# A change to a kernel

A Trainium2 kernel in raw Bass. Each change is traced through the code before it is run; then its result is given, and at the end why.

## The inputs

From the reference program:

~~~python
D_MODEL = 1024
BATCH = 1
SEQ = 512
DEPTH = 2
DEC_BATCH = 8
DEC_SEQ = 1
PAST_LEN = 2048
PAGE_SIZE = 128
N_A_LAYERS = DEPTH // 2
N_B_LAYERS = DEPTH - N_A_LAYERS
HEAD_DIM = 64
D_MEM = D_MODEL // 4
N_MEM_HEADS = D_MEM // HEAD_DIM
N_MEM_TOK = 256
D_RNN = D_MODEL - D_MEM
N_LRU_BLOCKS = D_RNN // HEAD_DIM
LRU_BLOCK = D_RNN // N_LRU_BLOCKS
CONV_W = 4
LRU_C = 8.0
N_HEADS = D_RNN // HEAD_DIM
N_KV_GROUPS = 4
HEADS_PER_GROUP = N_HEADS // N_KV_GROUPS
CMP_LEN = 32
CMP_STRIDE = 16
CMP_HID = 2 * HEAD_DIM
SEL_LEN = 64
N_SEL = 16
WINDOW = 512
N_BUCKETS = 32
MAX_DISTANCE = 1024
N_GROUPS = 4
EXPERTS_PER_GROUP = 8
N_EXPERTS = N_GROUPS * EXPERTS_PER_GROUP
D_EXPERT = 128
TOP_K_IN_GROUP = 2
ALPHA = (2 * DEPTH) ** 0.25
BETA = (8 * DEPTH) ** -0.25
Q_BLOCK = 128
LN_EPS = 1e-5
NEG = -1e30
FORCE = 1e9
SCALE = HEAD_DIM ** -0.5
D_IN_A = 2 * D_RNN + D_MEM
D_IN_B = N_HEADS * HEAD_DIM + 3 * N_HEADS + D_MEM
D_KV_SHARED = 3 * 2 * N_KV_GROUPS * HEAD_DIM
~~~

The reference program's inputs, by name, type and shape:

~~~text
x_prompt: float32 [1, 512, 1024]
x_sample: float32 [8, 1, 1024]
mem_prompt: float32 [1, 256, 1024]
cache_cmp_kv: float32 [160, 128, 2, 4, 64]
cache_slc_kv: float32 [160, 128, 2, 4, 64]
cache_win_kv: float32 [8, 512, 2, 4, 64]
cache_mem_kv: float32 [2, 8, 256, 2, 4, 64]
state_lru_h: float32 [1, 8, 768]
state_conv: float32 [1, 8, 3, 768]
page_table: int32 [8, 16]
w_in_a: float32 [1, 1024, 1792]
conv_w: float32 [1, 4, 768]
conv_b: float32 [1, 768]
w_rg: float32 [1, 12, 64, 64]
b_rg: float32 [1, 768]
w_ig: float32 [1, 12, 64, 64]
b_ig: float32 [1, 768]
lru_lambda: float32 [1, 768]
w_in_b: float32 [1, 1024, 1060]
w_kv_shared: float32 [1024, 1536]
cmp_pe: float32 [2, 32, 64]
cmp_w1: float32 [2, 2048, 128]
cmp_b1: float32 [2, 128]
cmp_w2: float32 [2, 128, 64]
rel_bias: float32 [32, 12]
w_mem_kv: float32 [2, 1024, 512]
w_out: float32 [2, 1024, 1024]
ln1_g: float32 [2, 1024]
ln1_b: float32 [2, 1024]
ln2_g: float32 [2, 1024]
ln2_b: float32 [2, 1024]
w_router_g: float32 [2, 1024, 4]
b_router_g: float32 [2, 4]
w_router_e: float32 [2, 1024, 32]
b_router_e: float32 [2, 32]
w_exp_gate: float32 [2, 32, 1024, 128]
w_exp_up: float32 [2, 32, 1024, 128]
w_exp_down: float32 [2, 32, 128, 1024]
~~~

## The kernel

This version passes the check below. Parts that the changes do not touch are left out, as marked.

~~~python
import math
from contextlib import ExitStack
import numpy as np
import concourse.bass as bass
from concourse import mybir
F32 = mybir.dt.float32
I32 = mybir.dt.int32
ALU = mybir.AluOpType
ACT = mybir.ActivationFunctionType
AX = mybir.AxisListType
P = 128
D = 1024
# ... lines 13 to 73 left out
def attention_duos():
    duos = [(0, qt, "mem", pair, 0) for qt in range(QT) for pair in range(2)]
    for qt in range(QT):
        duos += [(1, qt, "nsa", pair, hh) for pair in range(2) for hh in range(HPG)]
        duos += [(1, qt, "mem", pair, 0) for pair in range(2)]
    return duos
DUOS = attention_duos()
L_DUOS = [range(0, 8), range(8, len(DUOS))]
NSA_DUOS = [d for d in L_DUOS[1] if DUOS[d][2] == "nsa"]
# ... lines 83 to 86 left out
S_ORDER = [{"nsa": ["slc", "win", "cmp"], "mem": ["mem"]}, {"nsa": ["slc", "cmp", "win"], "mem": ["mem"]}]
E_ORDER = {"nsa": [("slc", 0), ("slc", 1), ("win", 0), ("win", 1), ("cmp", 0), ("cmp", 1)],
           "mem": [("mem", 0), ("mem", 1)]}
T_ORDER = {"nsa": [("slc", 0), ("slc", 1), ("win", 0), ("win", 1), ("cmp", 0)], "mem": [("mem", 0), ("mem", 1)]}
A_ORDER = {"nsa": ["slc", "win", "cmp"], "mem": ["mem"]}
DVE_SCALED = {"nsa": [("slc", 0), ("slc", 1), ("cmp", 0), ("cmp", 1)], "mem": [("mem", 0), ("mem", 1)]}
POOL_SCALED = {"nsa": [("win", 0), ("win", 1)], "mem": []}
B_ORDER = {"nsa": ["slc", "win"], "mem": ["mem"]}
# ... lines 95 to 108 left out
def build(nc, dr):
    ctx = ExitStack()
    with ctx:
# ... lines 112 to 180 left out
        KT_ = {"slc": ar(4160, 2, TOK), "win": ar(5200, 2, TOK)}
        VT_ = {"slc": ar(6240, 5, 256), "win": ar(7520, 5, 256)}
# ... lines 183 to 388 left out
        def duo_nk(d, br):
            layer, qt, kind, pair, hh = DUOS[d]
            return {"cmp": NCP, "mem": MEM}.get(br, (qt + 1) * P)
# ... lines 392 to 394 left out
        def duo_scores(d, br, half):
            layer, qt, kind, pair, hh = DUOS[d]
# ... lines 397 to 400 left out
            if br == "cmp":
                return q, kcT[r0:r0 + 64, pair, :]
            return q, KT_[br][r0:r0 + 64, pair, 0:duo_nk(d, br)]
        def duo_bank(d, br, half):
            if br == "cmp":
                return PS[:, 7, 32 * half:32 * half + NCP]
            return PS[:, {"win": 2}.get(br, 0) + half, 0:duo_nk(d, br)]
        def duo_probs(d, br, half):
            if DUOS[d][0] == 0:
                return P_MEM0[d % 3][:, half, :]
            if br == "cmp":
                return P_CMP[d % 3][:, half, 0:NCP]
            return P_ROWS[d % 3][:, 1 if br == "win" else 0, half, 0:duo_nk(d, br)]
        def duo_turned(d, br, half):
            if DUOS[d][0] == 0:
                return PT_MEM0[:, half, :]
            if br == "cmp":
                return PT_CMP[:, half, :]
            return PT_ROWS[:, 1 if br == "win" else 0, half, :]
        def duo_value(d, br, half, kt):
            layer, qt, kind, pair, hh = DUOS[d]
# ... lines 422 to 424 left out
            if br == "cmp":
                return vcp[0:NCP, a:a + 64]
            return VT_[br][:, kt, a:a + 64]
        def duo_head(d, half):
            layer, qt, kind, pair, hh = DUOS[d]
            return (2 * pair + half) * HPG + hh
        def duo_col(d, br, half):
            return half if br == "mem" else 3 * half + ("cmp", "slc", "win").index(br)
        def duo_out(d):
            return PS[:, 6, 0:128]
        def page_fill(eng, buf, kind, b, js, free, n, landed):
            rows = buf.rearrange("p (j x) -> p j x", j=PAGES)
            for at in range(0, len(js), 8):
# ... lines 438 to 440 left out
                for j, pg in zip(part, pgs):
                    eng.dma_start(rows[:, j], dr[kind][bass.ds(pg, 1)].rearrange("o p j -> (o p) j")).then_inc(landed, 16)
# ... lines 443 to 466 left out
        def _(sp):
# ... lines 468 to 493 left out
            def mem_fills(layer, ns=range(4)):
                for n in ns:
                    kind, b0 = "kkvv"[n], 4 * (n % 2)
                    f = 4 * layer + n
                    at_least(sp, kv_used, f - 1 if n >= 2 else 0)
                    sp.dma_start(mem_half[layer][f % 2], dr["mem" + kind][layer, b0:b0 + 4].rearrange("b p x -> p b x")
# ... lines 500 to 571 left out
        def _(pool):
# ... lines 573 to 654 left out
            for i, br in enumerate(("slc", "win")):
# ... lines 656 to 658 left out
            for i, d in enumerate(NSA_DUOS):
                pool.wait_ge(coefs_ready, i + 1)
                for half in range(2):
                    c, v = duo_col(d, "win", half), duo_probs(d, "win", half)
# ... lines 663 to 669 left out
        def _(pe):
# ... lines 671 to 789 left out
                f = 4 * layer
                pe.wait_ge(dm_pt, 1 + layer)
                for b in range(B):
                    if b % 4 == 0:
                        fill_landed(pe, f + 2 + b // 4)
                    for kt in range(2):
                        for pair in range(2):
                            n = b * 4 + pair * 2
                            mm = pe.matmul(PS[:, 7, 384 + n:384 + n + 2],
                                           mem_half[layer][b // 4][:, b % 4, kt * 256 + pair * P:kt * 256 + pair * P + P],
                                           PTM[layer][:, kt, n:n + 2], start=(n == 0 and kt == 0),
                                           stop=(b == 7 and kt == 1), skip_group_check=True)
                    if b % 4 == 3:
                        mm.then_inc(kv_used, 1)
            pe.wait_ge(bd_in, 16)
            pe.wait_ge(cmp_out, 16)
            for n in range(14):
                fm_unit(C_INA + n, X, both)
                if 2 <= n < 8:
                    gates_of(n - 2)
                if n == 9:
                    pe.wait_ge(gate_sig, 12)
                    sample_scores(0)
                if n == 10:
                    sample_turn(0)
                if n == 12:
                    sample_values(0)
            def duo_s(d, br, half):
                if d >= 1 and DUOS[d - 1][2] == "mem":
                    pe.wait_ge(exp_done, count_all(E_ORDER, d - 1))
                elif d >= 1:
                    held = {"mem": ("slc", half), "cmp": ("cmp", 1)}.get(br, (br, half))
                    pe.wait_ge(max_done, count_through(E_ORDER, d - 1, held))
                q, k = duo_scores(d, br, half)
                if br == "cmp" and half == 0:
                    pe.wait_ge(s_done[1], count_through(S_ORDER[1], d, "cmp"))
                pe.matmul(duo_bank(d, br, half), q, k, start=True, stop=True).then_inc(s_done[half], 1)
            def duo_t(d, br, half):
                if br == "win":
                    pe.wait_ge(win_scaled, count_through(POOL_SCALED, d, (br, half)))
                else:
                    pe.wait_ge(scaled, count_through(DVE_SCALED, d, (br, half)))
                if half == 0:
                    at_least(pe, pt_act, count_through(A_ORDER, d, br) - 1)
                else:
                    at_least(pe, pt_dve, count_through(B_ORDER, d, br) - 1)
                for i, (a, n) in enumerate(duo_tiles(d, br)):
                    mm = pe.transpose(PS[0:n, 4 + half, a:a + P], duo_probs(d, br, half)[:, a:a + n], ident[:])
                if br == "cmp":
                    pe.wait_ge(scaled, count_through(DVE_SCALED, d, ("cmp", 1)))
                    mm = pe.transpose(PS[0:NCP, 4, P:2 * P], duo_probs(d, br, 1), ident[:])
                mm.then_inc(pt_ready, 1)
            def duo_v(d, br, first=False, last=False):
                pe.wait_ge(pt_act, count_through(A_ORDER, d, br))
                if br != "cmp":
                    pe.wait_ge(pt_dve, count_through(B_ORDER, d, br))
                if first:
                    at_least(pe, o_moved, d)
                tiles = duo_tiles(d, br)
                for kt, (a, n) in enumerate(tiles):
                    for half in range(2):
                        r0 = 64 * half
                        mm = pe.matmul(duo_out(d)[r0:r0 + 64], duo_value(d, br, half, kt),
                                       duo_turned(d, br, half)[0:n, a:a + P], start=(first and kt == 0),
                                       stop=(last and kt == len(tiles) - 1))
                if last:
                    mm.then_inc(v_done, 1)
            def duo_step(d, ds, event):
                old, new = d - 2, d + 1
                olds = DUOS[old][2] if old in ds else None
                news = DUOS[new][2] if new in ds else None
                if olds:
                    br = "slc" if olds == "nsa" else "mem"
                    duo_t(old, br, 0)
                    if event:
                        at_least(pe, ev_done, sum(v < d for v in EVENT_DUO))
                    duo_t(old, br, 1)
                if news == "mem":
                    duo_s(new, "mem", 0)
                    duo_s(new, "mem", 1)
# ... lines 870 to 886 stand in the diff
                    duo_v(old, "cmp", last=True)
                if event and d in EVENT_DUO:
                    event(EVENT_DUO.index(d))
            def prompt_attention(layer, event=None):
                ds = L_DUOS[layer]
                for d in range(ds.start - 1, ds.stop + 2):
                    duo_step(d, ds, event)
            def norm(n):
                pe.wait_ge(*((acc_done, 2 * NRT * (n // 2 + 1)) if n % 2 else (lin_dve, KT * (n // 2 + 1))))
                for hf, (a, m) in enumerate(both):
                    for k in range(KT):
                        mm = pe.matmul(PS[:, 4 + hf, 0:m], onesD[:], R[:, k, a:a + m], start=(k == 0), stop=(k == 7))
                    mm.then_inc(mu_ready, 1)
                for hf, (a, m) in enumerate(both):
                    pe.wait_ge(sqr_ready, 2 * n + hf + 1)
                    for k in range(KT):
                        mm = pe.matmul(PS[:, 6 + hf, 0:m], onesD[:], MIX[:, k, a:a + m], start=(k == 0), stop=(k == 7))
                    mm.then_inc(var_ready, 1)
            def moe(layer):
                s0 = SUPERS * layer
                def weights(t, part):
                    home, landed, nth = pair_home(layer, t, part)
                    pe.wait_ge(landed, (16 if SEQ[t] < STATIC else 32) * nth)
                    return home
                def gate_up(t, part):
                    if part == 0:
                        at_least(pe, hid_done, s0 + t - 1)
                    w = weights(t, part)
                    for k in range(4):
                        for side in range(2):
                            r0 = SLOT * side
                            mm = pe.matmul(PS[r0:r0 + SLOT, t % 2, 0:2 * P], XT[t % 2][:, 4 * part + k, r0:r0 + SLOT],
                                           w[:, side, k * 256:k * 256 + 256],
                                           start=(part == 0 and k == 0), stop=(part == 1 and k == 3))
                            if k == 3:
                                mm.then_inc(mw_used, 1)
                def turn_hidden(t):
                    pe.wait_ge(hid_done, s0 + t + 1)
                    pe.transpose(PS[:, 2 + t % 2, 0:P], hidm[t % 2], ident[:]).then_inc(ht_ready, 1)
                def down(t):
                    w = weights(t, 2)
                    pe.wait_ge(ht_moved, s0 + t + 1)
                    at_least(pe, y_act, s0 + t)
                    at_least(pe, y_dve, s0 + t)
                    for h in range(2):
                        for side in range(2):
                            r0 = SLOT * side
                            mm = pe.matmul(PS[r0:r0 + SLOT, 6 + h, :], hidT[t % 2][:, r0:r0 + SLOT],
                                           w[:, side, h * 512:h * 512 + 512], start=True, stop=True)
                            if h == 1:
                                mm.then_inc(mw_used, 1)
                def turn_rows(t):
                    pe.wait_ge(xg_land[t % NXG], 16 * (len(range(t % NXG, SUPERS, NXG)) * layer + t // NXG + 1))
                    at_least(pe, xt_act, s0 + t)
                    at_least(pe, xt_dve, s0 + t)
                    for k in range(KT):
                        mm = pe.transpose(PS[:, 4 + k // 4, (k % 4) * P:(k % 4) * P + P],
                                          xg[t % NXG][:, k * P:k * P + P], ident[:])
                    mm.then_inc(xt_ready, 1)
                pe.wait_ge(x_ready, KT * (2 * layer + 1))
                for rt in range(NRT):
                    for k in range(KT):
                        mm = pe.matmul(PS[0:RT, 4, rt * 36:rt * 36 + 36], X[:, k, rt * RT:rt * RT + RT],
                                       wr[:, layer, k, :], start=(k == 0), stop=(k == KT - 1))
                mm.then_inc(lg_ready, 1)
                for n in range(2 * NRT + 1):
                    if n == 2 * NRT:
                        pe.wait_ge(rk_in, 16 * (1 + layer))
                        pe.wait_ge(og_ready, 1 + layer)
                        ranks = PS[:, 5, 0:EXPERTS * (NRT + 1)].rearrange("p (t e) -> p t e", e=EXPERTS)
                        ones = onesD[0:RT, :]
                        pe.matmul(ranks, ones, OEX[0:RT, 0:NRT + 1], start=True, stop=False)
                        for d in range(2, NRT + 1):
                            pe.matmul(ranks[:, d:], ones, OEX[0:RT, 1:NRT + 2 - d], start=False, stop=False)
                        pe.matmul(ranks, RK[0:RT, RK_UP:RK_UP + P], OEX[0:RT, 1:], start=False, stop=True
                                  ).then_inc(rank_ready, 1)
                        break
                    at_least(pe, xs_moved, 2 * NRT * layer + n - 3)
                    rt, h = divmod(n, 2)
                    for k in range(4):
# ... lines 967 to 1044 left out
            for u in range(21):
# ... lines 1046 to 1092 left out
                if u == 17:
# ... lines 1094 to 1096 left out
                    own_scores("win", 0)
# ... lines 1098 to 1111 left out
            def event(k):
# ... lines 1113 to 1138 left out
                elif what[0] == "recent":
# ... lines 1140 to 1142 left out
                    for s in range(2):
# ... lines 1144 to 1150 left out
                        mm = pe.matmul(PS[0:32, 5, 256 * s:256 * s + 256], OWNT[:, 128 + 32 * i:160 + 32 * i],
                                       VT_["win"][:, QT, :], start=False, stop=True)
# ... lines 1153 to 1177 left out
        def _(act):
# ... lines 1179 to 1257 left out
            def duo_turned_act(d, br):
                act.wait_ge(pt_ready, count_through(T_ORDER, d, (br, 0)))
                at_least(act, v_done, d)
                if br == "cmp":
# ... lines 1262 to 1265 left out
            def duo_move(d):
                layer, qt, kind, pair, hh = DUOS[d]
                act.wait_ge(v_done, d + 1)
                m = 6 + pair if kind == "mem" else pair * HPG + hh
                move(MIX[:, m, qt * P:qt * P + P], duo_out(d)).then_inc(o_moved, 1)
            def prompt_attention(layer, spread_factors=None):
                ds = L_DUOS[layer]
                for d in range(ds.start, ds.stop + 3):
                    kind = DUOS[d][2] if d in ds else None
# ... lines 1275 to 1277 left out
                    if kind:
                        duo_exp(d, *E_ORDER[kind][0])
# ... lines 1280 to 1283 left out
                    if kind:
                        duo_exp(d, *E_ORDER[kind][1])
                    if kind == "nsa":
                        duo_exp(d, "win", 0)
                    if olds == "nsa":
                        duo_turned_act(d - 2, "win")
                    if kind == "nsa":
                        duo_exp(d, "win", 1)
                        duo_exp(d, "cmp", 0)
                    if olds == "nsa":
                        duo_turned_act(d - 2, "cmp")
                    if kind == "nsa":
                        duo_exp(d, "cmp", 1)
# ... lines 1297 to 1344 left out
            for u in range(21):
# ... lines 1346 to 1360 left out
                else:
                    br, n = ("win", c - C_KVW) if c < C_KVS else ("slc", c - C_KVS)
# ... lines 1363 to 1407 left out
        def _(dve):
# ... lines 1409 to 1496 left out
                link(dve.memset(z, 0.0))
                for h2 in range(2):
                    r0 = 64 * h2
                    for pair in range(2):
                        v = z[r0:r0 + 64].rearrange("p (b x) -> p b x", x=68)
                        ins = dve.tensor_copy(v[:, :, pair * 34 + h2:pair * 34 + h2 + 1],
                                              q[r0:r0 + 64, pair, T:TOK].rearrange("p (b o) -> p b o", o=1))
                return ins
            def sample_max(layer):
                dve.wait_ge(kv_used, 4 * layer + 2)
                dve.tensor_reduce(st[0:MROWS, 0:1], PS[0:MROWS, 7, 0:MEM], AX.X, ALU.max, negate=True
                                  ).then_inc(dm_max, 1)
            def sample_probs(layer):
                L = LM[layer][0:MROWS]
                dve.wait_ge(dm_exp, 1 + layer)
                link(dve.reciprocal(st[0:MROWS, 2:3], st[0:MROWS, 1:2]))
                dve.tensor_scalar(L, L, st[0:MROWS, 2:3], None, ALU.mult).then_inc(dm_p, 1)
            def sample_turned(layer):
                dve.wait_ge(dm_t, 1 + layer)
                dve.tensor_copy(PTM[layer], PS[:, 7, MEM:MEM + 64].rearrange("p (t x) -> p t x", t=2)
                                ).then_inc(dm_pt, 1)
            def sample_out(layer):
                dve.wait_ge(kv_used, 4 * layer + 4)
                for h2 in range(2):
                    r0 = 64 * h2
                    v = PS[r0:r0 + 64, 7, 384:384 + MROWS].rearrange("p (b a x) -> p a b x", a=2, x=2)
                    ins = dve.tensor_copy(MIX[r0:r0 + 64, 6:8, T:TOK], v[:, :, :, h2])
                ins.then_inc(dm_out, 1)
            def duo_max(d, br, half):
                layer, qt, kind, pair, hh = DUOS[d]
                if br == "mem":
                    if half == 0:
                        dve.wait_ge(s_done[0], count_through(S_ORDER[0], d, br))
                        dve.wait_ge(s_done[1], count_through(S_ORDER[1], d, br))
                        dve.tensor_reduce(jst[:, d % 4, 0, 0:2], PS[:, 0:2, 0:MEM], AX.X, ALU.max, negate=True
                                          ).then_inc(max_done, 2)
                    return
                dve.wait_ge(s_done[half], count_through(S_ORDER[half], d, br))
                if br == "cmp" and half == 1:
                    dve.wait_ge(s_done[0], count_through(S_ORDER[0], d, br))
                if d - 3 >= L_DUOS[layer].start:
                    if DUOS[d - 3][2] == "mem":
                        dve.wait_ge(pt_ready, count_all(T_ORDER, d - 3))
                    else:
                        dve.wait_ge(pt_ready, count_through(T_ORDER, d - 3, (br, 0 if br == "cmp" else half)))
                nk, h, c = duo_nk(d, br), duo_head(d, half), duo_col(d, br, half)
                bias = cmpB[:, 8 * (QT - 1 - qt):8 * (QT - 1 - qt) + NCP, h] if br == "cmp" else TH[:, h, T - nk:T]
                dve.tensor_tensor_reduce(out=duo_probs(d, br, half), in0=duo_bank(d, br, half), in1=bias, scale=1.0,
                                         scalar=3.0e38, op0=ALU.add, op1=ALU.min, accum_out=jst[:, d % 4, 0, c:c + 1]
                                         ).then_inc(max_done, 1)
            def duo_coef(d):
                layer, qt, kind, pair, hh = DUOS[d]
                dve.wait_ge(exp_done, count_all(E_ORDER, d))
                if kind == "mem":
                    link(dve.reciprocal(jst[:, d % 4, 2, 0:2], jst[:, d % 4, 1, 0:2]))
                    return
                link(dve.reciprocal(jst[:, d % 4, 1, :], jst[:, d % 4, 1, :]))
                h = duo_head(d, 0)
                coef = jst[:, d % 4, 2, :].rearrange("p (a b) -> p a b", a=2)
                if qt == 0:
                    link(dve.tensor_scalar(jst[:, d % 4, 1, 0:6:3], jst[:, d % 4, 1, 0:6:3], pcol("valid", 0), None,
                                           ALU.mult))
                dve.tensor_tensor(coef, jst[:, d % 4, 1, :].rearrange("p (a b) -> p a b", a=2),
                                  spread(gates[:, qt, 3 * h:3 * h + 3], 0, 9, 2), ALU.mult).then_inc(coefs_ready, 1)
                dve.wait_ge(coefs_ready, NSA_DUOS.index(d) + 1)
            def duo_scale(d, br, half):
                c = duo_col(d, br, half)
                v = duo_probs(d, br, half)
                dve.tensor_scalar(v, v, jst[:, d % 4, 2, c:c + 1], None, ALU.mult).then_inc(scaled, 1)
            def duo_turned_dve(d, br):
                dve.wait_ge(pt_ready, count_through(T_ORDER, d, (br, 1)))
                at_least(dve, v_done, d)
                nk = duo_nk(d, br)
                dve.tensor_copy(duo_turned(d, br, 1)[:, 0:nk], PS[:, 5, 0:nk]).then_inc(pt_dve, 1)
            def prompt_attention(layer, event=None):
                ds = L_DUOS[layer]
                for d in range(ds.start, ds.stop + 2):
                    kind = DUOS[d][2] if d in ds else None
                    mids = DUOS[d - 1][2] if d - 1 in ds else None
                    olds = DUOS[d - 2][2] if d - 2 in ds else None
# ... lines 1577 to 1582 stand in the diff
                    if mids:
                        duo_coef(d - 1)
                        duo_scale(d - 1, *E_ORDER[mids][0])
                        duo_scale(d - 1, *E_ORDER[mids][1])
                    if placed:
# ... lines 1588 to 1602 stand in the diff
            def out_units(c0):
                for m in range(KT):
                    dve.wait_ge(w_used, c0 + m + 1)
                    bank = lin_bank(c0 + m)
                    dve.scalar_tensor_tensor(out=halves(R[:, m, :]), in0=halves(X[:, m, :]), scalar=ALPHA,
                                             in1=PS[:, bank:bank + 2, 0:HALF], op0=ALU.mult, op1=ALU.add
                                             ).then_inc(lin_dve, 1)
            def norm(n):
                for hf, (a, m) in enumerate(both):
                    dve.wait_ge(mu_ready, 2 * n + hf + 1)
                    dve.tensor_tensor(R[:, :, a:a + m], R[:, :, a:a + m], bcast(PS[:, 4 + hf, 0:m], 0, KT),
                                      ALU.subtract).then_inc(xm_ready, 1)
                for hf, (a, m) in enumerate(both):
                    dve.wait_ge(var_ready, 2 * n + hf + 1)
                    dve.tensor_scalar(rs[:, a:a + m], PS[:, 6 + hf, 0:m], EPS, None, ALU.add).then_inc(ve_ready, 1)
                dve.wait_ge(xm_ready, 2 * n + 2)
                for hf, (a, m) in enumerate(both):
                    dve.wait_ge(std_ready, 2 * n + hf + 1)
                    link(dve.reciprocal(rs[:, a:a + m], rs[:, a:a + m]))
                    dve.tensor_tensor(R[:, :, a:a + m], R[:, :, a:a + m], bcast(rs[:, a:a + m], 0, KT),
                                      ALU.mult).then_inc(nrm_ready, 1)
            def router(layer):
                rampg = bcast(rowc[0:RT, 2 * NSB:2 * NSB + EGRP], 0, NRT)
                ramp8 = bcast(rowc[0:RT, 2 * NSB + EGRP:ROWC], 0, NRT)
                dve.wait_ge(lg_ready, 1 + layer)
                lg = LG[0:RT]
                sc = [SC[0:RT, i, :] for i in range(12)]
                og, tg, le, o1, o2, t8 = OG[0:RT], TG[0:RT], LE[0:RT], O1[0:RT], O2[0:RT], T8[0:RT]
                link(dve.tensor_tensor(lg, PS[0:RT, 4, 0:NRT * 36].rearrange("p (t x) -> p t x", t=NRT),
                                       bcast(rb[0:RT, layer, :], 0, NRT), ALU.add))
                def top(vals, width, ramp, onehot, tmp, mx, mr):
                    link(dve.tensor_reduce(mx, vals, AX.X, ALU.max))
                    link(dve.tensor_tensor(tmp, vals, bcast(mx, 1, width), ALU.is_equal))
                    link(dve.tensor_tensor(tmp, tmp, ramp, ALU.mult))
                    link(dve.tensor_reduce(mr, tmp, AX.X, ALU.max))
                    link(dve.tensor_tensor(onehot, tmp, bcast(mr, 1, width), ALU.is_equal))
                top(lg[:, :, 0:EGRP], EGRP, rampg, og, tg, sc[0], sc[1])
                dve.memset(OEX[0:RT, 0], 0.0)
                dve.memset(OEX[0:RT, NRT + 1], 0.0)
                dve.tensor_tensor(tg, lg[:, :, 0:EGRP], bcast(sc[0], 1, EGRP), ALU.subtract)
                lex = lg[:, :, EGRP:36].rearrange("p t (g e) -> p t g e", g=EGRP)
                m1 = M1[0:RT]
                link(dve.tensor_tensor(m1, lex, bcast(og, 2, EPG), ALU.mult))
                link(dve.tensor_reduce(le, m1.rearrange("p t g e -> p t e g"), AX.X, ALU.add))
                top(le, EPG, ramp8, o1, t8, sc[2], sc[1])
                link(dve.scalar_tensor_tensor(out=le, in0=o1, scalar=NEG, in1=le, op0=ALU.mult, op1=ALU.add))
                top(le, EPG, ramp8, o2, t8, sc[5], sc[1])
                o12 = O12[0:RT]
                for i, o in enumerate((o1, o2)):
                    ins = dve.tensor_tensor(o12[:, i].rearrange("p t (g e) -> p t g e", g=EGRP), bcast(og, 2, EPG),
                                            bcast(o, 1, EGRP), ALU.mult)
                link(ins)
                dve.tensor_tensor(OEX[0:RT, 1:NRT + 1], o12[:, 0], o12[:, 1], ALU.add).then_inc(og_ready, 1)
                dve.tensor_tensor(sc[3], sc[5], sc[2], ALU.subtract).then_inc(rmax_ready, 1)
                dve.wait_ge(rk_in, 16 * (1 + layer))
                val = RK[0:RT, RK_VAL:RK_VAL + 6 * NRT].rearrange("p (i v) -> p i v", v=3)
                dve.wait_ge(rexp_ready, 1 + layer)
                link(dve.tensor_reduce(sc[6], tg, AX.X, ALU.add))
                link(dve.tensor_scalar(sc[8], sc[4], 1.0, None, ALU.add))
                link(dve.tensor_tensor(sc[7], sc[6], sc[8], ALU.mult))
                link(dve.reciprocal(val[:, 0:NRT, 0], sc[7]))
                link(dve.tensor_tensor(val[:, NRT:, 0], val[:, 0:NRT, 0], sc[4], ALU.mult))
                dve.wait_ge(rank_ready, 1 + layer)
                cnt, nov, cum, delta = [CNT[:, i, :] for i in range(4)]
                ranks = PS[0:RT, 5, 0:EXPERTS * NRT].rearrange("p (t e) -> p t e", e=EXPERTS)
                link(dve.tensor_scalar(cnt, PS[:, 5, EXPERTS * NRT:EXPERTS * (NRT + 1)], float(D), None, ALU.mult))
                link(dve.tensor_tensor(N8, bcast(cnt, 1, 8), bcast(RK[:, RK_TH:RK_TH + 8], 0, EXPERTS), ALU.is_gt))
                link(dve.tensor_reduce(nov, N8, AX.X, ALU.add))
                link(dve.tensor_tensor_scan(cum, RK[:, RK_ONE:RK_ONE + EXPERTS], nov, 0.0, ALU.mult, ALU.add))
                link(dve.tensor_tensor(delta, cum, nov, ALU.subtract))
                link(dve.scalar_tensor_tensor(out=delta, in0=delta, scalar=float(SLOT),
                                              in1=RK[:, RK_DC:RK_DC + EXPERTS], op0=ALU.mult, op1=ALU.add))
                sm = SM[0:RT]
                link(dve.scalar_tensor_tensor(out=sm, in0=ranks, scalar=float(SLOT) / D, in1=bcast(delta[0:RT], 0, NRT),
                                              op0=ALU.is_ge, op1=ALU.mult))
                link(dve.scalar_tensor_tensor(out=sm, in0=ranks, scalar=float(D), in1=sm, op0=ALU.mult, op1=ALU.add))
                link(dve.tensor_tensor(sm, sm, bcast(RK[0:RT, RK_E64:RK_E64 + EXPERTS], 0, NRT), ALU.add))
                p12, sl = P12[0:RT], SL[0:RT]
                link(dve.tensor_tensor(p12, bcast(sm, 0, 2), o12, ALU.mult))
                link(dve.tensor_reduce(sl[:, 0, :].rearrange("p (k t) -> p k t", k=2), p12, AX.X, ALU.add))
# ... lines 1683 to 1796 left out
            for br in ("slc", "win"):
# ... lines 1798 to 1960 left out
def kernel(**inputs):
# ... lines 1962 to 2077 left out
    dr = {k: nc.dram_tensor(k, list(v.shape), mybir.dt.from_np(v.dtype), kind="ExternalInput").ap()
          for k, v in dram.items()}
    dr.update({k: nc.dram_tensor(k, s, F32, kind="ExternalOutput").ap() for k, s in outs.items()})
    dr.update({k: nc.dram_tensor(k, s, F32, kind="Internal").ap() for k, s in scratch.items()})
# ... lines 2082 to 2097 left out
    slc, win = rows
# ... lines 2099 to 2101 left out
    s_win = np.concatenate([o["o_winold"].reshape(B, T - 1, 2, GRP, HD), win[T:, None]], axis=1)
    s_conv = np.concatenate([state[:, 1:], xr[3:, None]], axis=1)
    leaves = (y[None, :T], y[T:, None], cmp_[None, :T], slc[None, :T], win[None, :T], mem, h[None, :1],
              xr[None, None, :3], cmp_[T:, None], slc[T:, None], s_win, h[None, 1:], s_conv[None])
    return tuple(f(a) for a in leaves)
~~~

## The check

Each version is built for the chip and then run in the instruction-level simulator with its race detector on. The run must end, and the outputs must be finite and agree with the reference within bounds. A version can fail by a data race, a semaphore race, a deadlock, NaN or inf, wrong values, a read of memory that it has not written, or a refusal by the build. The simulator fills memory that was never written with NaN and refuses most reads of bytes that still belong to an earlier tile.

## Change 1, to the kernel above

~~~diff
--- before.py
+++ after.py
@@ -870,17 +870,16 @@
                 elif news:
                     duo_s(new, "slc", 0)
                     duo_s(new, "slc", 1)
+                    duo_s(new, "win", 0)
+                    duo_s(new, "cmp", 1)
+                    duo_s(new, "win", 1)
+                    duo_s(new, "cmp", 0)
                 if olds == "nsa":
                     duo_t(old, "win", 0)
                     duo_t(old, "win", 1)
                     duo_v(old, "slc", first=True)
                 elif olds:
                     duo_v(old, "mem", first=True, last=True)
-                if news == "nsa":
-                    duo_s(new, "win", 0)
-                    duo_s(new, "cmp", 1)
-                    duo_s(new, "win", 1)
-                    duo_s(new, "cmp", 0)
                 if olds == "nsa":
                     duo_t(old, "cmp", 0)
                     duo_v(old, "win")
@@ -1577,6 +1576,11 @@
                     if kind:
                         duo_max(d, *E_ORDER[kind][0])
                         duo_max(d, *E_ORDER[kind][1])
+                    if kind == "nsa":
+                        duo_max(d, "win", 0)
+                        duo_max(d, "win", 1)
+                        duo_max(d, "cmp", 0)
+                        duo_max(d, "cmp", 1)
                     placed = event and d - 1 in EVENT_DUO
                     if olds and not placed:
                         duo_turned_dve(d - 2, B_ORDER[olds][0])
@@ -1588,15 +1592,8 @@
                         event(EVENT_DUO.index(d - 1))
                     if olds and placed:
                         duo_turned_dve(d - 2, B_ORDER[olds][0])
-                    if kind == "nsa":
-                        duo_max(d, "win", 0)
                     if olds == "nsa":
                         duo_turned_dve(d - 2, "win")
-                    if kind == "nsa":
-                        duo_max(d, "win", 1)
-                    if kind == "nsa":
-                        duo_max(d, "cmp", 0)
-                        duo_max(d, "cmp", 1)
                     if mids == "nsa":
                         duo_scale(d - 1, "cmp", 0)
                         duo_scale(d - 1, "cmp", 1)
~~~

### Trace

1. Hunks. PE `duo_step`: the four scores `duo_s(new, "win"/"cmp")` (banks 2, 3, 7; `s_done`) move ahead of `duo_t(old, "win")` and `duo_v(old, "slc")`. DVE first hunk: `duo_max(d, ...)` for win 0, win 1, cmp 0, cmp 1 now comes right after slc (reads banks 2, 3, 7; writes `duo_probs`, `jst[:, d % 4, 0]`; `max_done`). DVE second hunk: the old win and cmp maxima are deleted around `duo_turned_dve(d - 2, "win")`. No tile, shape or operand changes.

2. Do the counts still mean the same? `E_ORDER["nsa"]` is slc0, slc1, win0, win1, cmp0, cmp1, and the new DVE order is exactly that. `S_ORDER[0]` is slc, win, cmp; PE half 0 issues slc, win, cmp. `S_ORDER[1]` is slc, cmp, win; PE half 1 issues slc, cmp, win. `T_ORDER`, `A_ORDER` and `B_ORDER` emissions keep their relative order. Each move carries its waits inside the helper.

3. Score banks: may PE overwrite unread scores? At step d, new=d+1 waits on `max_done` through d's (win,0), (win,1), and for cmp through (cmp,1). Bank 7 is rewritten only after both cmp maxima of d. If d is mem, `exp_done` through all of d holds; ACT issues that after the exps of the preceding nsa duos, each exp needing its maximum. Bank 7 inside one duo: cmp0 is written last on half 0, max (cmp,0) waits `s_done[0]` through cmp, and PE writes land in issue order, so cmp1 has landed too. No bank collision between these pairs.

4. Probabilities: max(d,win) writes `P_ROWS[d % 3]`, last used by d-3. The wait is `pt_ready` through (win, half) of d-3, or (cmp,0), or all of T for a mem duo. T itself waited on `win_scaled` or `scaled`, hence after the Pool or DVE scaling. The cmp increment follows both cmp transposes. `jst[:, d % 4, 0]` was last used by d-4; DVE already waited on `exp_done` for d-2 in iteration d-1. Ordered.

5. Deadlock, first trips. With s the first duo of layer 1, PE step s-1 has no old and issues six scores for s; step s issues those of s+1, needing max(s), which DVE gives at the head of iteration s with no d-3 wait. Step s+1 likewise has no old. Step s+2 is the first with T(s), and its scores for s+3 need max(s+2), available from the scores of step s+1.

6. Deadlock, middle. DVE iteration d now blocks at its head on the scores of d and T(d-3,cmp), both of PE step d-1. What does step d-1 need? Scores of d: max(d-1), head of DVE iteration d-1. T(d-3,win,1): `pt_dve` for slc of d-3, iteration d-1 `duo_turned_dve`. V(d-3,slc): `o_moved` at d-3, a move of d-4 in ACT iteration d-1. T(d-3,cmp): scaling from iteration d-2 and the ACT copy of win in iteration d-1. V(d-3,win): `pt_dve` of win, iteration d-1. Nothing reaches DVE iteration d.

7. ACT in iteration d-1: exp(d-1,win1) and exp(d-1,cmp) need max(d-1), early in DVE iteration d-1; its turned copies need T(d-3), PE step d-1. The exact place of `duo_move` in the ACT loop is left out; its v_done wait is for a duo finished one PE step earlier, so it cannot wait on the current step.

8. Last trips: for d past the end `kind` is None and no maximum is issued. Mem duos take the untouched branch.

9. Events: DVE `event` in iteration d now follows the win and cmp maxima of d. PE event(d-1) comes at the end of step d-1, after the scores and T(d-3,cmp), so these maxima never need the event. PE step d waits on `ev_done` before `duo_t(old, br, 1)`, which still precedes the moved scores. DVE event precedes the slc copy as before when placed.

10. Could the cmp maximum on bank 7 now overlap an event's PE writes? The printed event writes bank 5 (`PS[0:32, 5, ...]`); DVE maxima read 0 to 3 and 7. The other event bodies are left out. Bank 5 is covered by the `ev_done` wait before the half 1 transpose. Nothing printed places an event in 2, 3 or 7.

11. Transposed banks 4 and 5 and output bank 6 keep their `pt_act`, `pt_dve` and `o_moved` waits; moving scores ahead changes none of them.

12. Weighing: the riskiest new access is the early max(d,win or cmp) writing `P_ROWS`/`P_CMP` of slot d % 3, closed by `dve.wait_ge(pt_ready, count_through(T_ORDER, d - 3, ...))`. The remaining doubt lies in unseen event bodies. The forecast is a pass.

Verdict before the run: it passes the check (chance of passing: 86 in 100).

### Result

The version passed the check. It also gave the right result on a Trainium2 chip.

## Why change 1 passed

A near version deadlocked:

~~~text
DeadlockException: Deadlock detected!
simulate(): machine quiescent with 25 timeline(s) still parked — deadlock:
  core 0 I-12318: parked on SemWait { wait: SyncWait { sync_type: semaphore, id: 162, ant_name: Some("pt_ready"), wait_mode: sem_ge_imm, wait_value: Some(19), wait_reg: None }, receive_overhead_ns: 4 }
  core 0 I-14216: parked on SemWait { wait: SyncWait { sync_type: semaphore, id: 162, ant_name: Some("pt_ready"), wait_mode: sem_ge_imm, wait_value: Some(20), wait_reg: None }, receive_overhead_ns: 11 }
[cut]
~~~

From that version to this one:

~~~diff
--- before.py
+++ after.py
@@ -1580,4 +1580,6 @@
                         duo_max(d, "win", 0)
                         duo_max(d, "win", 1)
+                        duo_max(d, "cmp", 0)
+                        duo_max(d, "cmp", 1)
                     placed = event and d - 1 in EVENT_DUO
                     if olds and not placed:
@@ -1593,7 +1595,4 @@
                     if olds == "nsa":
                         duo_turned_dve(d - 2, "win")
-                    if kind == "nsa":
-                        duo_max(d, "cmp", 0)
-                        duo_max(d, "cmp", 1)
                     if mids == "nsa":
                         duo_scale(d - 1, "cmp", 0)
~~~

The easiest break is a cycle between PE and DVE. In step d PE now issues all six scores of duo d+1 before `duo_t(old, "win", 0)` and `duo_t(old, "win", 1)`, with old = d-2. The cmp scores wait on `count_through(E_ORDER, d - 1, held)` with `held` = `("cmp", 1)`, which here means the maxima of duo d through cmp 1. Those maxima must therefore not stand behind anything that needs the win transposes of duo d-2.

The near version kept `duo_max(d, "cmp", 0)` and `duo_max(d, "cmp", 1)` after `duo_turned_dve(d - 2, "win")`. PE then waits for the cmp maximum, DVE waits for the win transpose, and that transpose stands later on PE.

The message fits. Eight mem duos give 16 `pt_ready` increments, and duo 8 adds slc at 17 and 18 and win at 19 and 20. The parked waits for 19 and 20 are likely ACT's and DVE's win copies of duo 8; the PE wait is not among the printed lines. Moving the two cmp maxima ahead of both old copies opens the cycle. The cycle needs only that each engine meets its waits in program order. The early writes into slot `d % 3` stay protected by the `pt_ready` wait on duo d-3 inside `duo_max`.

The trace in hindsight. Step 6 decided it: scores of d need max(d-1), at the "head of DVE iteration d-1", ahead of every old copy. It did not spell out that cmp maxima after the win copy would close a cycle. Step 4 closed the slot reuse correctly.

Step 8 is false in "Mem duos take the untouched branch": with an old mem duo and a new nsa duo, `duo_v(old, "mem", first=True, last=True)` now comes after the four moved scores, and DVE's moved maxima also pass the old mem copy. The new-mem score branch itself is untouched.

Steps 6 and 7 rested on the left-out place of `duo_move`, and steps 9 and 10 on left-out event bodies. The simulator pass settles these doubts for the checked run; the chip run adds a right result there.

To carry over. When matmuls that wait on maxima are hoisted above transposes, check on the other engine that each of those maxima, the last one included, is issued before any copy that waits for those transposes.
